# A change to a kernel

A Trainium2 kernel in raw Bass. Each change is traced through the code before it is run; then its result is given, and at the end why.

## The inputs

From the reference program:

~~~python
D_MODEL = 1024
BATCH = 1
SEQ = 1024
DEPTH = 1
DEC_BATCH = 8
DEC_SEQ = 4
PAST_LEN = 4096
PAGE_SIZE = 128
D_MIX = D_MODEL
HG_WIDTH = D_MIX // 2
HG_HEADS = 4
HG_DK = HG_WIDTH // HG_HEADS
HG_DV = HG_DK
HG_CHUNK = 64
NSA_WIDTH = D_MIX - HG_WIDTH
NSA_HEADS = 8
NSA_DK = NSA_WIDTH // NSA_HEADS
NSA_KV_HEADS = 2
NSA_GROUP = NSA_HEADS // NSA_KV_HEADS
CMP_STRIDE = 16
CMP_BLOCK = 32
CMP_PARTS = CMP_BLOCK // CMP_STRIDE
CMP_HIDDEN = 4 * NSA_DK
SLC_BLOCK = 64
SLC_TOPK = 16
WINDOW = 512
WIN_QBLOCK = 128
SLC_QBLOCK = 16
N_KV_SLOTS = 4
D_FF = 2816
CONV_W = 3
EPS = 1e-6
COL_KV = N_KV_SLOTS * NSA_KV_HEADS * NSA_DK
COL_WIN = 2 * NSA_KV_HEADS * NSA_DK
COL_GATE = 3 * NSA_HEADS
SPLITS = (HG_WIDTH, HG_WIDTH, HG_WIDTH, HG_WIDTH, NSA_WIDTH, COL_KV, COL_WIN, COL_GATE)
D_IN = 4 * HG_WIDTH + NSA_WIDTH + COL_KV + COL_WIN + COL_GATE
kernel_name = "hgrn2_nsa_convffn_hybrid_step"
_drawn_inputs = setup_inputs
def setup_inputs(seed: int = 0) -> dict:
    key = jax.random.key(seed)
    ks = jax.random.split(key, 24)
    f32 = jnp.float32
    nrm = lambda k, shape, scale=1.0: scale * jax.random.normal(k, shape, f32)
    n_pages = PAST_LEN // PAGE_SIZE
    n_used = DEC_BATCH * n_pages
    n_pool = n_used + n_used // 4
    win_len = min(WINDOW, PAST_LEN)
    page_table = jax.random.permutation(ks[3], n_pool)[:n_used].reshape(DEC_BATCH, n_pages).astype(jnp.int32)
    return {
        "x_prompt": nrm(ks[0], (BATCH, SEQ, D_MODEL)),
        "x_sample": nrm(ks[1], (DEC_BATCH, DEC_SEQ, D_MODEL)),
        "cache_nsa_kv": nrm(ks[2], (DEPTH, n_pool, PAGE_SIZE, N_KV_SLOTS, NSA_KV_HEADS, NSA_DK)),
        "cache_win_kv": nrm(ks[4], (DEPTH, DEC_BATCH, win_len, 2, NSA_KV_HEADS, NSA_DK)),
        "state_hgrn": nrm(ks[5], (DEPTH, DEC_BATCH, HG_HEADS, HG_DK, HG_DV), 0.3),
        "state_ffn_conv": nrm(ks[6], (DEPTH, DEC_BATCH, CONV_W - 1, D_FF)),
        "page_table": page_table,
        "norm1": 1.0 + nrm(ks[7], (DEPTH, D_MODEL), 0.05),
        "w_in": nrm(ks[8], (DEPTH, D_MODEL, D_IN), D_MODEL ** -0.5),
        "hg_lb_logits": nrm(ks[9], (DEPTH + 1, HG_WIDTH)),
        "hg_norm": 1.0 + nrm(ks[10], (DEPTH, HG_WIDTH), 0.05),
        "cmp_pe": nrm(ks[11], (DEPTH, 2, CMP_PARTS, CMP_STRIDE, NSA_DK), 0.5),
        "cmp_w1": nrm(ks[12], (DEPTH, 2, CMP_PARTS, CMP_STRIDE, NSA_DK, CMP_HIDDEN), (CMP_BLOCK * NSA_DK) ** -0.5),
        "cmp_w2": nrm(ks[13], (DEPTH, 2, CMP_HIDDEN, NSA_DK), CMP_HIDDEN ** -0.5),
        "w_out": nrm(ks[14], (DEPTH, D_MIX, D_MODEL), D_MIX ** -0.5),
        "norm2": 1.0 + nrm(ks[15], (DEPTH, D_MODEL), 0.05),
        "w_gate": nrm(ks[16], (DEPTH, D_MODEL, D_FF), D_MODEL ** -0.5),
        "w_val": nrm(ks[17], (DEPTH, D_MODEL, D_FF), D_MODEL ** -0.5),
        "conv_w": nrm(ks[18], (DEPTH, CONV_W, D_FF), CONV_W ** -0.5),
        "conv_b": nrm(ks[19], (DEPTH, D_FF), 0.02),
        "w_down": nrm(ks[20], (DEPTH, D_FF, D_MODEL), D_FF ** -0.5),
        "norm_f": 1.0 + nrm(ks[21], (D_MODEL,), 0.05),
    }
def setup_inputs(seed=0):
    import zlib
    import numpy as np
    out = dict(_drawn_inputs(seed))
    spreads = {}
    factors = {'conv_b': 5.743}
    for name, (base, spread) in spreads.items():
        noise = np.random.default_rng([zlib.crc32(name.encode()), seed]).standard_normal(out[name].shape)
        drawn = base * np.exp(spread * noise) if base else spread * noise
        out[name] = jnp.asarray(drawn.astype(out[name].dtype))
    for name, factor in factors.items():
        out[name] = (out[name] * factor).astype(out[name].dtype)
    return out
~~~

## The kernel

This version passes the check below. Parts that the changes do not touch are left out, as marked.

~~~python
from contextlib import ExitStack
import concourse.bass as bass
from concourse import mybir
F32 = mybir.dt.float32
F32R = mybir.dt.float32r
I32 = mybir.dt.int32
U32 = mybir.dt.uint32
ALU = mybir.AluOpType
ACT = mybir.ActivationFunctionType
AX = mybir.AxisListType
P = 128
D = 1024
# ... lines 13 to 17 left out
NT = T // P + 1
HGW = 512
# ... lines 20 to 40 left out
    def __init__(self, eng, sem, base=0):
        self.eng, self.sem, self.base, self.n = eng, sem, base, 0
# ... lines 43 to 52 left out
    at = np.arange(P + DT)
# ... lines 54 to 74 left out
def project_in(nc, io, keep, scratch, consts_sb):
    qh, fg, qn = keep["qh"], keep["fg"], keep["qn"]
    ident = consts_sb["ident"]
    GW = 256
    FM = [HGW, HGW + GW, 0, GW, 4 * HGW, 4 * HGW + GW]
    TM = [(2 * HGW + GW * i, GW, GW * i) for i in range(4)] + [(5 * HGW + GW * i, GW, 2 * HGW + GW * i) for i in range(2)]
    TM.append((6 * HGW, D_IN - 6 * HGW, 3 * HGW))
    GROUPS = [(c, GW) for c in FM] + [(c, w) for c, w, _ in TM]
# ... lines 83 to 88 left out
    for g in range(len(TM)):
        for t in range(NT):
            units.append(("tm", g, t, 0, TM[g][1]))
# ... lines 92 to 97 left out
    with ExitStack() as ctx:
        sb = lambda name, shape, dt=F32: ctx.enter_context(nc.sbuf_tensor(name, shape, dt))
        sem = lambda name: counted(ctx.enter_context(nc.semaphore(name)), consts_sb["used"][1])
# ... lines 101 to 121 left out
        xH, xL = two("xH", [P, KD, TOK]), two("xL", [P, KD, TOK])
        raw = sb("raw1", [P, KD, LW])
        wH, wL = two("wH1", [P, 2, KD, LW]), two("wL1", [P, 2, KD, LW])
        stage = sb("stage", [P, 4, LW])
        sq = stage[:].rearrange("p s n -> p (s n)")[:, 0:D]
        bank = [ctx.enter_context(nc.psum_tensor(f"pj{i}", [P, 512], F32)) for i in range(8)]
        x_in = [sem(f"p1_x_in{i}") for i in range(3)]
        xt_ready, low_added, w1H_ready = sem("p1_xt_ready"), sem("p1_low_added"), sem("p1_w1H_ready")
        ss_ready = sem("p1_ss_ready")
        root_ready = sem("p1_root_ready")
        rstd_ready = sem("p1_rstd_ready")
        xn_ready = sem("p1_xn_ready")
        xT_ready = sem("p1_xT_ready")
        xT_kept = sem("p1_xT_kept")
        g1_in = sem("p1_g1_in")
        w_in_s = consts_sb["soft"]["p1_w_in0"]
# ... lines 138 to 144 stand in the diff
        hq_out, qT_out = sem("p1_hq_out"), sem("p1_qT_out")
        page_in, pe_in, idx_step, pe_high = (sem(f"p1_{n}") for n in ("page_in", "pe_in", "idx_step", "pe_high"))
        def rows(t):
            return P if t < NT - 1 else DT
        def evacuate(eng, u, kind, g, a, n0, nw, copy, gate=None, lows=None):
            eng.wait_ge(unit_ready, u + 1)
            b = bank[u % 8]
            done = kept[on_act[u]]
            if kind == "fm" and g < 4:
                copy((fg, qh)[g // 2][:, 2 * (g % 2) + a, n0:n0 + nw], b[:, 0:nw]).then_inc(done, 1)
            elif kind == "fm":
                a += 2 * (g % 2)
                copy(qn[:, 2 * a, n0:n0 + nw], b[0:64, 0:nw])
                copy(qn[:, 2 * a + 1, n0:n0 + nw], b[64:128, 0:nw]).then_inc(done, 1)
            else:
                j = u - first_tm
                if j >= 4:
                    eng.wait_ge(stored[j % 4], 16 * (j // 4))
# ... lines 163 to 186 left out
        def _(sp):
# ... lines 188 to 198 left out
                             io["cmp_pe"][0, k].rearrange("q (s u) d -> (u d) q s", u=2), allow_slow_non_contiguous=True).then_inc(pe_in, 16)
            flat = io["page_table"].rearrange("b (h p) -> (b h) p", h=2)
            for c in range(8):
                sp.dma_start(page[c:P:8, :], flat.rearrange("n p -> p n"), allow_slow_non_contiguous=True).then_inc(page_in, 16)
            sp.dma_start(part4[:], io["c_part4"]).then_inc(page_in, 16)
            evacuated(sp, first_tm - 1)
            sp.dma_start(scratch["q_T"], qn[:]).then_inc(qT_out, 16)
            for j in range(NT * len(TM)):
                u = first_tm + j
                g, t = units[u][1], units[u][2]
                w, c0 = TM[g][1], TM[g][2]
                sp.wait_ge(kept[on_act[u]], nth[u])
                sp.dma_start(scratch["z_tok"][t * P:t * P + rows(t), c0:c0 + w],
                             stage[0:rows(t), j % 4, 0:w]).then_inc(stored[j % 4], 16)
                if g == 3 and t < HH:
                    sp.wait_ge(a_ready, t + 1)
# ... lines 215 to 222 stand in the diff
        @block.gpsimd
        def _(pool):
            for j, (c, w) in enumerate(GROUPS):
                if j >= 1:
                    pool.wait_ge(wL_ready, j)
                pool.dma_start(raw[:, :, 0:w], io["w_in"][0].rearrange("(k p) n -> p k n", p=P)[:, :, c:c + w]).then_inc(w_in_s, 16)
                if j == after_fm(2):
                    pool.wait_ge(qT_out, 16)
                    pool.wait_ge(idx_step, 4)
                    for i in range(2):
                        for half in range(2):
                            nc.gpsimd.indirect_dma_start(keep["X"][i][:, half].rearrange("p t n -> p (t n)"), None, cache,
                                                         bass.IndirectOffsetOnAxis(ap=idx[:, half, i:i + 1], axis=0)).then_inc(x_in3[i], 16)
                if j == after_fm(5):
                    pool.wait_ge(hq_out, 16 * 3 * HH)
                    for k in range(2):
                        for q in range(2):
                            pool.dma_start(keep["w1"][:, :, k, q], io["cmp_w1"][0, k, q].rearrange("(s u) d h -> (u d) s h", u=2)
                                           ).then_inc(consts_sb["soft"]["p3_w1_in"], 16)
# ... lines 242 to 244 left out
        def _(act):
# ... lines 246 to 288 left out
            def block_weights_high(s):
                if s == 0:
                    act.wait_ge(consts_sb["soft"]["p3_w1_in"], 64)
                nc.scalar.copy(keep["w1H"][:, s].rearrange("p k q h -> p (k q h)"), keep["w1"][:, s].rearrange("p k q h -> p (k q h)")
                               ).then_inc(w1H_ready, 1)
# ... lines 294 to 308 left out
        def _(dve):
# ... lines 310 to 377 left out
            for u, (kind, g, a, n0, nw) in enumerate(units):
# ... lines 379 to 386 left out
                if (kind, g, a) in block_weights:
                    s = block_weights.index((kind, g, a))
                    dve.wait_ge(w1H_ready, s + 1)
                    nc.vector.tensor_tensor(keep["w1L"][:, s].rearrange("p k q h -> p (k q h)"), keep["w1"][:, s].rearrange("p k q h -> p (k q h)"),
                                            keep["w1H"][:, s].bitcast(F32).rearrange("p k q h -> p (k q h)"), ALU.subtract)
# ... lines 392 to 438 left out
def prompt_attention(nc, io, keep, scratch, consts_sb):
# ... lines 440 to 490 left out
    with ExitStack() as ctx:
        sb = lambda name, shape, dt=F32: ctx.enter_context(nc.sbuf_tensor("a4_" + name, shape, dt))
        sem = lambda name: ctx.enter_context(nc.semaphore("p4_" + name))
# ... lines 494 to 537 left out
        def _(sp):
            for h in range(R):
# ... lines 540 to 542 left out
                if h == 1:
                    for b in range(DB // 2):
                        for g in range(NG):
                            tok = T + DS * (DB // 2 + b)
                            dst = scratch["o_mix"][tok:tok + DS, HGW + 256 * g:HGW + 256 * g + 256]
                            sp.dma_start(dst.rearrange("t (r d) -> t r d", d=DK), keep["ob"][32 * b + 16 * g:32 * b + 16 * g + 16, 1, :]
                                         ).then_inc(consts_sb["soft"]["p7_o_out"], 16)
            sp.wait_ge(consts_sb["soft"]["p7_o_out"], 256)
            sp.wait_ge(kT_ready, 4)
            sp.wait_ge(vL_ready, 2)
            for k in range(4):
                sp.dma_start(keep["w5a"][:, k], io["w_out"][0, k * P:(k + 1) * P, :]).then_inc(consts_sb["soft"]["p5_w_in0"], 16)
            for a in range(NG * NQ):
# ... lines 556 to 559 left out
                if a == NQ:
                    sp.wait_ge(s_ready, units[NU // 2].fill0)
                    for k in range(4):
                        sp.dma_start(keep["w5b"][:, k], io["w_out"][0, (4 + k) * P:(5 + k) * P, :]).then_inc(consts_sb["soft"]["p5_w_in1"], 16)
                if a == NQ + 4:
                    sp.wait_ge(qL_ready, R)
                    for t in range(2):
                        sp.wait_ge(oT_out[t], 16 * (NQ // 2 + 1))
                        rows = slice(t * P, t * P + P)
                        done = consts_sb["soft"][f"p5_front_in{t}"]
# ... lines 570 to 593 left out
        def _(act):
# ... lines 595 to 606 left out
            def probabilities(u, b):
# ... lines 608 to 616 left out
                for i, h in enumerate(heads_of(u, b)):
                    c = place(u, i)
                    nc.scalar.activation(Pr_of(u)[:, h, 0:u.w], ps[(u.fill0 + b) % 2][:, c:c + u.w], ACT.Exp,
                                         bias=nm[:, u.n, h:h + 1], accum_out=den[:, u.n, h:h + 1]).then_inc(e_ready, 1)
# ... lines 621 to 748 left out
        def _(pe):
# ... lines 750 to 756 left out
            def scores(u, b):
# ... lines 758 to 761 left out
                for i, h in enumerate(heads_of(u, b)):
                    c0 = place(u, i)
                    if u.kind == CMP:
                        nc.tensor.matmul(s[:, c0:c0 + 512], eye[:], cmask[:], start=True, stop=True)
                        for t in range(NQ):
                            for part, keys in enumerate((KCH, KCL)):
                                last = nc.tensor.matmul(s[:, c0 + CB * t:c0 + CB * t + CB], Q[u.g][:, h, t * P:t * P + P], keys[:, u.g, :],
# ... lines 769 to 843 left out
def project_out(nc, io, keep, scratch, consts_sb):
    ident, hf = consts_sb["ident"], keep["hf"]
    with ExitStack() as ctx:
        sb = lambda name, shape: ctx.enter_context(nc.sbuf_tensor("a5_" + name, shape, F32))
        sem = lambda name: ctx.enter_context(nc.semaphore("p5_" + name))
# ... lines 849 to 856 left out
        to = [ctx.enter_context(nc.psum_tensor(f"to{i}", [P, 4, P], F32)) for i in range(2)]
        py = [ctx.enter_context(nc.psum_tensor(f"py{i}", [P, 512], F32)) for i in range(4)]
        th = [ctx.enter_context(nc.psum_tensor(f"th{i}", [P, 4, P], F32)) for i in range(2)]
        soft = consts_sb["soft"]
        w_in = [soft["p5_w_in0"], soft["p5_w_in1"]]
        wH_ready, wL_ready, oL_ready = sem("wH_ready"), sem("wL_ready"), sem("oL_ready")
        g2_in, x1_out = sem("g2_in"), [soft["p5_x1_out0"], soft["p5_x1_out1"]]
# ... lines 864 to 872 left out
        rs = keep["hg_ss"]
# ... lines 874 to 882 left out
        def arrived(eng, t):
            if t < FRONT:
                eng.wait_ge(soft[f"p5_front_in{t}"], 48)
# ... lines 886 to 888 left out
        def _(sp):
# ... lines 890 to 907 left out
            sp.dma_start(keep["raw"][:], io["w_gate"][0].rearrange("(k p) n -> p k n", p=P)[:, :, 0:2 * P]).then_inc(soft["p6_wu_in0"], 16)
# ... lines 909 to 938 left out
        def _(act):
# ... lines 940 to 957 left out
            for t in range(NT):
# ... lines 959 to 983 left out
                if t == 8:
                    act.wait_ge(y_ready, 2 * NT)
                    act.wait_ge(soft["p6_wu_in0"], 16)
# ... lines 987 to 1117 left out
def feed_forward(nc, io, keep, scratch, consts_sb):
# ... lines 1119 to 1172 left out
    with ExitStack() as ctx:
        sb = lambda name, shape, dt=F32: ctx.enter_context(nc.sbuf_tensor("a6_" + name, shape, dt))
        sem = lambda name: ctx.enter_context(nc.semaphore("p6_" + name))
# ... lines 1176 to 1190 left out
        S = sb("S", [P, 2, 4, P])
# ... lines 1192 to 1211 left out
        soft = consts_sb["soft"]
        wu_in = [soft[f"p6_wu_in{a}"] for a in range(2)]
        wd_in = [soft[f"p6_wd_in{i}"] for i in range(RING)]
        front_ready = [sem(f"front_in{j}") for j in range(NGR)]
        a_in = [None, soft["p6_a_in1"], soft["p6_a_in2"]]
# ... lines 1217 to 1771 left out
def select(nc, io, keep, scratch, consts_sb):
    ident = consts_sb["ident"]
    z = scratch["z_tok"]
    NS = 8
# ... lines 1776 to 1778 left out
    with ExitStack() as ctx:
        sb = lambda name, shape, dt=F32: ctx.enter_context(nc.sbuf_tensor("a5_" + name, shape, dt))
        sem = lambda name: counted(ctx.enter_context(nc.semaphore("p7_" + name)), consts_sb["used"][7])
# ... lines 1782 to 1795 left out
        new_tok, qblk, gates = keep["new_tok"], keep["qblk"], keep["gates_s"]
# ... lines 1797 to 1832 left out
        front_in, blocks_front = consts_sb["soft"]["p7_front_in"], consts_sb["soft"]["p7_blocks_in"]
        kv_in, kw_in = ([sem(f"{n}{i}") for i in range(2)] for n in ("kv_in", "kw_in"))
        rs_step, rs_root = sem("rs_step"), sem("rs_root")
        rs = keep["hg_ss"]
        v_in = [consts_sb["soft"][f"p7_v_in{i}"] for i in range(3)]
# ... lines 1838 to 1845 left out
        o_out = consts_sb["soft"]["p7_o_out"]
        pt_kept = [sem("pt_kept_dve"), sem("pt_kept_act")]
        kc_clear, kcH_ready, kc_ready = (sem(n) for n in ("kc_clear", "kcH_ready", "kc_ready"))
        mask_in, four_in = consts_sb["soft"]["p7_mask_in"], consts_sb["soft"]["p7_four_in"]
# ... lines 1850 to 1909 left out
        def _(act):
# ... lines 1911 to 1922 left out
            def block_exps(G):
# ... lines 1924 to 1926 left out
                nc.scalar.activation(Pc[:, 0:NCD - 1], sc[G][:, 0:NCD - 1], ACT.Exp, bias=col[:, G, 0:1], scale=SCALE,
                                     accum_out=col[:, G, 1:2]).then_inc(c_exp, 1)
            def window_exps(G):
                act.wait_ge(w_max, G + 1)
                nc.scalar.activation(Sw[:, G, :], Sw[:, G, :], ACT.Exp, bias=col[:, G, 2:3], scale=SCALE,
                                     accum_out=col[:, G, 3:4]).then_inc(w_exp, 1)
            def probabilities(G):
                act.wait_ge(m_ready, G + 1)
                for i in range(4):
# ... lines 1936 to 1938 left out
                    nc.scalar.activation(piece, piece, ACT.Exp, bias=col[:, G, 4:5], scale=SCALE, accum_out=den[:, G, i:i + 1]).then_inc(e_ready, 1)
# ... lines 1940 to 2124 left out
        def _(pe):
# ... lines 2126 to 2133 left out
            def window_score(G):
                pe.wait_ge(kw_kept, NB * G + NB)
                for b in range(NB * G, NB * G + NB):
                    r = 32 * (b % NB)
                    last = nc.tensor.matmul(sw[G][r:r + 32, :], qblk[:, b, :], KwT[b % NB // 2][:, b % 2, :], start=True, stop=True)
                last.then_inc(sw_ready, 1)
            def small_scores(G):
# ... lines 2141 to 2144 left out
                for b in range(NB * G, NB * G + NB):
                    r = 32 * (b % NB)
                    nc.tensor.matmul(sc[G][r:r + 32, 0:256], qblk[:, b, :], kvc[:, b, 0:256], start=True, stop=True)
                for a in range(2):
                    for b in range(NB * G, NB * G + NB):
                        r = 32 * (b % NB)
                        last = nc.tensor.matmul(sc[G][r:r + 32, 256 + DS * a:260 + DS * a], qblk[:, b, :], knT[:, a, DS * b:DS * b + DS], start=True, stop=True)
# ... lines 2152 to 2268 left out
def compress_and_scan(nc, io, keep, scratch, consts_sb):
# ... lines 2270 to 2272 left out
    NS = 8
# ... lines 2274 to 2279 left out
    with ExitStack() as ctx:
        sb = lambda name, shape, dt=F32: ctx.enter_context(nc.sbuf_tensor("a3_" + name, shape, dt))
        sem = lambda name: counted(ctx.enter_context(nc.semaphore("p3_" + name)), consts_sb["used"][3])
# ... lines 2283 to 2285 left out
        w1, w1L, w1H = keep["w1"], keep["w1L"], keep["w1H"]
        X.append(sb("X2", [P, 2, 4, 512]))
        XP = X[2][:].rearrange("p h (i t) n -> p (h i) (t n)", i=2).rearrange("p i (t n) -> p i t n", t=4)
        SPLIT = 6
        XTH, XTL = (sb(n, [P, 2, 2, NG, 258], F32R) for n in ("XTH", "XTL"))
        KTH, KTL = (sb(n, [P, 2, 512], F32R) for n in ("KTH", "KTL"))
        qpH, qpL = (sb(n, [P, 2, 7 * 32], F32R) for n in ("qpH", "qpL"))
        hs = sb("hs", [P, 2, 2, NG, 256])
        w2 = sb("w2", [P, 2, 2, DK])
        bias = sb("bias", [P, 4])
        brow = sb("brow", [2, 512])
        prow = sb("prow", [P, 2, 256])
        ones = sb("ones", [2, 2])
        pe2, idx = keep["pe2"], keep["idx"]
        qblk = keep["qblk"]
# ... lines 2301 to 2312 left out
        attT = sb("attT", [P, 2, P])
# ... lines 2314 to 2316 left out
        S = sb("S", [P, 2, P])
# ... lines 2318 to 2324 left out
        hg = ctx.enter_context(nc.psum_tensor("chg", [P, 512], F32))
# ... lines 2326 to 2328 left out
        x_in = [consts_sb["soft"][f"p3_x_in{i}"] for i in range(3)]
        row_ready, row_kept, bias_ready, bias_kept, q_ready = (sem(n) for n in ("row_ready", "row_kept", "bias_ready", "bias_kept", "q_ready"))
        xt_clear = sem("xt_clear")
        w1H_ready, w1L_ready = sem("w1H_ready"), sem("w1L_ready")
# ... lines 2333 to 2342 left out
        sx_in0, sx_in1 = (consts_sb["soft"][f"p7_sx_in{i}"] for i in range(2))
# ... lines 2344 to 2364 left out
        LAST = NS * NU
        PAIRS = NS * DB
# ... lines 2367 to 2446 left out
        def _(sp):
# ... lines 2448 to 2481 left out
            def first_scores():
# ... lines 2483 to 2488 left out
                for b in range(DB // 2):
                    sp.dma_start(keep["room0"][32 * b:32 * b + 32, 0:PAST].rearrange("r (s x) -> r s x", s=NS),
                                 scratch["s_x"][b].rearrange("s r x -> r s x")).then_inc(sx_in0, 16)
            def second_scores():
# ... lines 2493 to 2498 left out
                for b in range(DB // 2):
                    sp.dma_start(keep["room1"][32 * b:32 * b + 32, 0:PAST].rearrange("r (s x) -> r s x", s=NS),
                                 scratch["s_x"][DB // 2 + b].rearrange("s r x -> r s x")).then_inc(sx_in1, 16)
            def third_values():
                sp.wait_ge(mm_ready, 2 * (PAIRS + 4))
                for i in range(3):
                    sp.wait_ge(v_out[i], 16 * len(range(i, TILES, 3)))
                sp.dma_start(keep["room2"][:], scratch["v_s"][0, 2]).then_inc(consts_sb["soft"]["p7_v_in2"], 16)
            def first_values(c):
                sp.wait_ge(mm_ready, (2 * (PAIRS + 6), 2 * LAST)[c])
                sp.dma_start(keep["V7"][c][:], scratch["v_s"][0, c]).then_inc(consts_sb["soft"][f"p7_v_in{c}"], 16)
            def first_blocks():
                sp.wait_ge(s_ready, PAIRS)
                for i in range(2):
                    sp.wait_ge(c_out[i], 16 * (DB // 4))
                sp.dma_start(keep["kvc"][:, 0:DB // 2], scratch["kvc"][0:DB // 2].rearrange("b p x -> p b x")
                             ).then_inc(consts_sb["soft"]["p7_blocks_in"], 16)
            def scores(n):
                sp.wait_ge(s_kept, n + 1)
                sp.dma_start(scratch["s_x"][n // 2, 4 * (n % 2):4 * (n % 2) + 4].rearrange("s r x -> (s r) x"), sx[:, n % 2, :]).then_inc(s_out2[n % 2], 16)
# ... lines 2519 to 2524 stand in the diff
            sp.dma_start(tokb[:], io["c_tokb"]).then_inc(hc_in, 16)
            sp.dma_start(normw[:], io["hg_norm"].to_broadcast([P, HGW])).then_inc(hc_in, 16)
            for g in range(NG):
                sp.dma_start(q_raw[DK * g:DK * g + DK], scratch["q_T"][:, R * g:R * g + R, T:TOK]).then_inc(q_in, 16)
            for n in range(1, 4):
                chunk_in(n)
            state_in(0)
            for dst, src in ((keep["new_tok"][:], z[T:TOK, 1280:1792]), (keep["gates_s"][:], z[T:TOK, 1792:1816]),
                             (keep["gates_p"][:], z[0:T, 1792:1816].rearrange("(t p) n -> p t n", p=P))):
                sp.dma_start(dst, src).then_inc(consts_sb["soft"]["p7_front_in"], 16)
            sp.dma_start(w2[:], io["cmp_w2"][0].rearrange("k (h p) d -> p k h d", p=P)).then_inc(w_in, 16)
            for j in range(2):
                values(j)
            for at in range(LAST):
                u, s = at // NS, at % NS
                if at == NS:
# ... lines 2541 to 2586 left out
        def _(act):
            flat = lambda x, s: x[:, s].rearrange("p k q h -> p (k q h)")
            def exponentials(n):
                r = unit(n)[2]
                act.wait_ge(sub_ready, n + 1)
                if n >= 2:
                    act.wait_ge(o_kept, n - 1)
                    act.wait_ge(s_ready2, states(n - 2))
                    if decode(n - 2):
                        act.wait_ge(d_kept, 2 * ((n - 2) // NH1) + 2)
                ls = levels(n)
                w = W[:, n % 2, ls[0][0]:NL, 0:r]
                nc.scalar.activation(w, w, ACT.Exp)
                nc.scalar.activation(EA[:, n % 2, 0:r], akq[:, n % 4, 0, 0:r], ACT.Exp)
                nc.scalar.activation(KE[:, n % 2, 0:r], KE[:, n % 2, 0:r], ACT.Exp).then_inc(exp_ready, 1)
            def squares(n):
                r = unit(n)[2]
                act.wait_ge(o_kept, n + 1)
                nc.scalar.activation(osq[0:r], ob[0:r, n % 3], ACT.Square, accum_out=keep["hg_ss"][0:r, n % NH1, n // NH1:n // NH1 + 1]).then_inc(sq_ready, 1)
            def hidden(u, k):
                act.wait_ge(mm_ready, 2 * (NS * u + NS - 1) + k + 1)
                if u == 0:
                    act.wait_ge(bias_kept, 1)
# ... lines 2610 to 2614 left out
                for m in range(2):
                    last = nc.scalar.activation(hs[:, k, m, :, :], ph[2 * k + m][:].rearrange("p (g n) -> p g n", g=NG),
                                                ACT.Silu, bias=bias[:, 2 * k + m:2 * k + m + 1])
                last.then_inc(hs_ready, 1)
            def hidden_prompt(k):
                act.wait_ge(rows_turned, k + 1)
                for m in range(2):
                    last = nc.scalar.activation(hs[:, k, m, :, 0:NCP], ph[2 * k + 1][:, P * m:P * m + P].rearrange("p (g n) -> p g n", g=NG),
                                                ACT.Silu, bias=bias[:, 2 * k + m:2 * k + m + 1])
# ... lines 2624 to 2629 left out
            def high_parts(at, k):
                u, s = at // NS, at % NS
                act.wait_ge(t_ready[k], at + 1)
                if at >= 2:
                    act.wait_ge(mm_ready, 2 * (at - 2) + k + 1)
                for g in range(NG):
                    for a in range(2):
                        nc.scalar.copy(turned(XTH, u, s, k, g, a), split(bank(at, k)[:], u, k, g, a)).then_inc(h_ready, 1)
            def keys_high(at):
                if at >= PAIRS:
                    return
                act.wait_ge(t_ready[2], at + 1)
                if at >= 2:
                    act.wait_ge(s_ready, at - 1)
                nc.scalar.copy(KTH[:, at % 2, :], bank(at, 2)[:]).then_inc(kh_ready, 1)
            act.wait_ge(xt_clear, 1)
            high_parts(0, 0)
            act.wait_ge(consts_sb["soft"]["p3_w1_in"], 64)
# ... lines 2648 to 2655 stand in the diff
                    keep_scores(2 * u)
                elif u >= 1 and s == 0:
                    keep_scores(2 * u - 1)
                for k in range(2):
                    if at + 1 < LAST:
                        high_parts(at + 1, k)
                    if s == NS - 1:
                        hidden(u, k)
                keys_high(at + 1)
                if at % 2 == 0 and at // 2 + 1 < NN:
                    exponentials(at // 2 + 1)
                if at % 2 == 1:
                    squares(at // 2)
            for k in range(2):
                hidden_prompt(k)
        @block.vector
        def _(dve):
            forget(dve, consts_sb["used"][1])
            flat = lambda x, s: x[:, s].rearrange("p k q h -> p (k q h)")
            def weigh(n):
                r = unit(n)[2]
                k, q = akq[:, n % 4, 2, 0:r], akq[:, n % 4, 1, 0:r]
                dve.wait_ge(exp_ready, n + 1)
                for l, half in levels(n):
                    w = halves(W[:, n % 2, l, 0:r], half)
                    nc.vector.tensor_tensor(w[:, :, 0:half], w[:, :, 0:half], halves(k, half)[:, :, 0:half], ALU.mult)
                    nc.vector.tensor_tensor(w[:, :, half:], w[:, :, half:], halves(q, half)[:, :, half:], ALU.mult)
                nc.vector.tensor_tensor(KE[:, n % 2, 0:r], KE[:, n % 2, 0:r], k, ALU.mult)
                last = nc.vector.tensor_tensor(QA[:, n % 2, 0:r], EA[:, n % 2, 0:r], q, ALU.mult)
                if decode(n):
                    last.then_inc(qa_step, 1)
                    dve.wait_ge(qa_step, n // NH1 + 1)
                    last = nc.vector.tensor_tensor(QAm[:], QA[:, n % 2, 0:r].unsqueeze(1).to_broadcast([P, DB, DT]), tokb[:], ALU.mult)
                last.then_inc(w_ready, 1)
            posts = Steps(dve, post_step)
            def pairs(n):
                dve.wait_ge(a_done, n + 1)
                if decode(n):
                    nc.vector.tensor_copy(KEtd[:], hg[0:DT, P:2 * P])
                    posts(nc.vector.tensor_tensor(prod[0:DT, 0:3, :], hg[0:DT, 0:96].rearrange("p (l t) -> p l t", l=3), hmask[0:DT, 3:6, :], ALU.mult))
                    nc.vector.tensor_reduce(attTd[:], prod[0:DT, 0:3, :].rearrange("p l t -> p t l"), AX.X, ALU.add).then_inc(a_kept, 1)
                    return
                t = attT[:, n % 2, :]
                posts(nc.vector.tensor_tensor(prod[:], hg[:, 0:192].rearrange("p (l t) -> p l t", l=6), hmask[:], ALU.mult))
                nc.vector.tensor_copy(t[0:64, 64:P], hg[0:64, 192 + 64:192 + P])
                for b in range(2):
                    nc.vector.tensor_copy(t[64 * b:64 * b + 32, 64 * b + 32:64 * b + 64], hg[64 * b:64 * b + 32, 192 + 64 * b + 32:192 + 64 * b + 64])
                nc.vector.tensor_copy(KEt[:, n % 2, :], hg[:, 320:448])
# ... lines 2704 to 2707 left out
            def results(n):
# ... lines 2709 to 2713 left out
                nc.vector.tensor_copy(ob[0:r, n % 3], hg[0:r, at:at + P]).then_inc(o_kept, 1)
                if k == 0:
                    if h >= 2:
                        dve.wait_ge(s_out, 16 * (h - 1))
                    nc.vector.tensor_copy(S[:, h % 2, :], hg[:, P:2 * P]).then_inc(s_ready2, 1)
                elif k < NC:
                    s = S[:, h % 2, :]
                    nc.vector.scalar_tensor_tensor(s, s, EA[:, n % 2, P - 1:P], hg[:, P:2 * P], ALU.mult, ALU.add).then_inc(s_ready2, 1)
            def decoded(n, half):
                h = n // NH1
                dve.wait_ge(d_done, 2 * h + half + 1)
                for b in range(4 * half, 4 * half + 4):
                    last = nc.vector.scalar_tensor_tensor(S0[:, b, :], S0[:, b, :], EA[:, n % 2, DS * b + DS - 1:DS * b + DS],
                                                          hg[:, P * (b % 4):P * (b % 4) + P], ALU.mult, ALU.add)
# ... lines 2728 to 2737 left out
            def low_parts(at, k):
                u, s = at // NS, at % NS
                for g in range(NG):
                    dve.wait_ge(h_ready, 8 * at + 4 * k + 2 * g + 2)
                    for a in range(2):
                        hi = turned(XTH, u, s, k, g, a)
                        last = nc.vector.tensor_tensor(turned(XTL, u, s, k, g, a), split(bank(at, k)[:], u, k, g, a), hi.bitcast(F32), ALU.subtract)
                last.then_inc(l_ready, 1)
            def keys(at):
                if at >= PAIRS:
                    return
                dve.wait_ge(kh_ready, at + 1)
                nc.vector.tensor_tensor(KTL[:, at % 2, :], bank(at, 2)[:], KTH[:, at % 2, :].bitcast(F32), ALU.subtract).then_inc(kt_ready, 1)
            def block_maxima(G, at):
                dve.wait_ge((sx_in0, sx_in1)[G], 64)
                x = keep[f"room{G}"][:, 0:PAST].rearrange("p (sa hj c) -> p hj sa c", hj=64, c=4)
                nc.vector.tensor_reduce(keep["bm"][:, G, at], x[:, at], AX.XY, ALU.max)
            def queries(u):
                if u >= 2:
                    dve.wait_ge(s_ready, NS * (u - 1))
                nc.vector.tensor_copy(qpH[:, u % 2, 96:128], qblk[:, u, :]).then_inc(qp_ready, 1)
                dve.wait_ge(qp_ready, 2 * u + 1)
# ... lines 2760 to 2782 stand in the diff
                                             q_raw[DK * g:DK * g + DK].rearrange("p r (b t) -> p r b t", t=DS))
            last.then_inc(q_ready, 1)
# ... lines 2785 to 2803 stand in the diff
                if at % 2 == 0:
                    pairs(n)
                    if at == LAST - 2:
                        block_maxima(0, slice(16, 32))
                        for i in range(2):
                            block_maxima(1, slice(16 * i, 16 * i + 16))
                    if decode(n):
                        results(n)
                else:
                    if decode(n):
                        for half in range(2):
                            if at == LAST - 1:
                                block_maxima(half, slice(32, 48))
                            decoded(n, half)
                        if n + 1 < NN:
                            weigh(n + 1)
                    else:
                        if n + 1 < NN:
                            weigh(n + 1)
# ... lines 2823 to 2829 left out
        def _(pe):
            def turn(at, kind):
                u, s = at // NS, at % NS
# ... lines 2833 to 2848 left out
            def project(at, k):
                u, s = at // NS, at % NS
                n = 256 if u < DB else NCP
                pe.wait_ge(l_ready, 2 * at + k + 1)
                if u >= 1 and s == 0:
                    pe.wait_ge(hs_ready, 2 * (u - 1) + k + 1)
                for m in range(2 if u < DB else 1):
                    out = ph[2 * k + m][:].rearrange("p (g n) -> p g n", g=NG)
                    for q in range(2):
                        for part, (w, x) in enumerate(((w1H, XTH), (w1L, XTH), (w1H, XTL))):
                            flags = {"start": s + q + part == 0, "stop": s == NS - 1 and q == 1 and part == 2}
                            if u < DB:
                                last = nc.tensor.matmul(out[:, :, 0:n], w[:, s, k, q, m * P:(m + 1) * P], x[:, s % 2, k, :, q:q + n], **flags)
                            else:
                                last = nc.tensor.matmul(ph[2 * k][:, 0:256], x[:, s % 2, k].rearrange("p g n -> p (g n)")[:, q:q + P], w[:, s, k, q, :], **flags)
                last.then_inc(mm_ready, 1)
# ... lines 2865 to 2869 left out
            def score(at):
                u, s = at // NS, at % NS
# ... lines 2872 to 2883 left out
                for part, (q, keys) in enumerate(((qpH, KTH), (qpL, KTH), (qpH, KTL))):
                    last = nc.tensor.matmul(st[:], q[:, u % 2, at0:at0 + P], keys[:, at % 2, :], start=(s % 4 + part == 0), stop=(s % 4 == 3 and part == 2))
                last.then_inc(s_ready, 1)
            def blocks(u):
                n = 256 if u < DB else NCP
                pe.wait_ge(hs_ready, 2 * u + 1)
                if u == 0:
                    pe.wait_ge(w_in, 16)
                if u < DB:
                    pe.wait_ge(s_kept, min(2 * u + 3, 2 * DB))
                else:
                    pe.wait_ge(c_kept, DB)
                for g in range(NG):
                    out = st[DK * g:DK * g + DK, 0:n] if u < DB else st[0:DK, DK * g:DK * g + NCP]
                    for m in range(2):
                        last = nc.tensor.matmul(out, w2[:, 0, m, :], hs[:, 0, m, g, 0:n], start=(m == 0), stop=(m == 1))
                last.then_inc(c_ready, 1)
                pe.wait_ge(hs_ready, 2 * u + 2)
                for t in range(2 if u < DB else 1):
                    w = min(P, n)
                    for g in range(NG):
                        for m in range(2):
# ... lines 2906 to 2913 stand in the diff
                        for q in range(2):
# ... lines 2915 to 2921 stand in the diff
                    last = nc.tensor.matmul(hg[:, 2 * c:2 * c + 2], brow[:, P * c:P * c + P], ones[:], start=True, stop=True)
                last.then_inc(bias_ready, 1)
            def levels_in(n):
                pe.wait_ge(w_ready, n + 1)
                if n == 0:
                    pe.wait_ge(bias_kept, 1)
                else:
                    pe.wait_ge(o_kept, n)
                    pe.wait_ge(s_ready2, states(n - 1))
                    if decode(n - 1):
                        pe.wait_ge(d_kept, 2 * ((n - 1) // NH1) + 2)
            def decode_products(n):
                r = unit(n)[2]
                w = W[:, n % 2]
                k, q = akq[:, n % 4, 2, 0:r], akq[:, n % 4, 1, 0:r]
                levels_in(n)
                for i in range(2):
                    nc.tensor.matmul(hg[0:DT, 32 * i:32 * i + 32], w[:, 5 + i, 0:r], w[:, 5 + i, 0:r], start=True, stop=True)
                nc.tensor.matmul(hg[0:DT, 64:96], k, q, start=True, stop=True)
                nc.tensor.transpose(hg[0:DT, P:2 * P], KE[:, n % 2, 0:r], ident[:]).then_inc(a_done, 1)
            def wide_products(n):
                w = W[:, n % 2]
                levels_in(n)
                nc.tensor.matmul(hg[0:64, 192 + 64:192 + P], w[:, 0, 0:64], w[:, 0, 64:P], start=True, stop=True)
                for b in range(2):
                    c = 64 * b
                    nc.tensor.matmul(hg[c:c + 32, 192 + c + 32:192 + c + 64], w[:, 1, c:c + 32], w[:, 1, c + 32:c + 64], start=True, stop=True)
            def small_products(n, levels):
                w = W[:, n % 2]
                k, q = akq[:, n % 4, 2], akq[:, n % 4, 1]
                for i in levels:
                    for b in range(4):
                        x = slice(32 * b, 32 * b + 32)
                        left, right = (k[:, x], q[:, x]) if i == 5 else (w[:, 2 + i, x], w[:, 2 + i, x])
                        nc.tensor.matmul(hg[x, 32 * i:32 * i + 32], left, right, start=True, stop=True)
            def turn_keys(n):
                nc.tensor.transpose(hg[:, 320:448], KE[:, n % 2, :], ident[:]).then_inc(a_done, 1)
            def outputs(n):
# ... lines 2960 to 2962 left out
                if decode(n):
                    out = hg[0:DT, 256:384]
                    pe.wait_ge(s0_in, 16 * (h + 1))
                    nc.tensor.matmul(out, attTd[:], v, start=True, stop=False)
                    for b in range(DB):
                        last = nc.tensor.matmul(out, QAm[:, b, :], S0[:, b, :], start=False, stop=(b == DB - 1))
                    last.then_inc(b_done, 1)
                    return
                nc.tensor.matmul(hg[:, 0:P], attT[:, n % 2, :], v, start=True, stop=(c == 0))
                if c > 0:
                    nc.tensor.matmul(hg[:, 0:P], QA[:, n % 2, :], S[:, h % 2, :], start=False, stop=True)
                nc.tensor.matmul(hg[:, P:2 * P], KEt[:, n % 2, :], v, start=True, stop=True).then_inc(b_done, 1)
            def new_states(n, half):
                h = n // NH1
                pe.wait_ge(o_kept, n + 1)
                pe.wait_ge(vs_ready, h + 1)
                if half == 1:
                    pe.wait_ge(d_kept, 2 * h + 1)
# ... lines 2981 to 2994 stand in the diff
                chunk = at % 2 == 0 and not decode(n)
                if chunk and n >= 1:
# ... lines 2997 to 3002 stand in the diff
                score(at)
                if chunk:
                    if n == 0:
                        wide_products(n)
                    small_products(n, (4, 5) if n >= 1 else range(6))
                    turn_keys(n)
                elif at % 2 == 0:
                    decode_products(n)
                elif decode(n):
                    new_states(n, 0)
                else:
                    outputs(n)
                if decode(n):
                    if at % 2 == 0:
                        outputs(n)
# ... lines 3018 to 3023 left out
def hybrid_step(nc, io):
    with ExitStack() as ctx:
# ... lines 3026 to 3028 left out
            "q_T": nc.dram_tensor("q_T", [64, NH, TOK], F32).ap(),
            "x1": nc.dram_tensor("x1", [TOK, D], F32).ap(),
            "o_T": nc.dram_tensor("o_T", [HGW, T], F32).ap(),
            "o_mix": nc.dram_tensor("o_mix", [TOK, D], F32).ap(),
            "s_x": nc.dram_tensor("s_x", [DB, 8, 32, 512], F32).ap(),
            "v_s": nc.dram_tensor("v_s", [2, 4, P, DB // 2, 2, 4, P], F32).ap(),
            "a_T": nc.dram_tensor("a_T", [FF // P, P, TOK], F32).ap(),
            "hq": nc.dram_tensor("hq", [3, HH, P, TOK], F32).ap(),
            "kvc": nc.dram_tensor("kvc", [DB, P, 512], F32).ap(),
        }
        consts = {"ident": sb("ident", [P, P]), "in": ctx.enter_context(nc.semaphore("ident_in"))}
        with nc.Block() as block:
            @block.sync
            def _(sp):
                sp.dma_start(consts["ident"][:], io["c_ident"]).then_inc(consts["in"], 16)
                sp.wait_ge(consts["in"], 16)
# ... lines 3045 to 3051 stand in the diff
            keep["kcT_p"] = mid.enter_context(nc.sbuf_tensor("kcT_p", [DK, NG, NCP - 1], F32))
            keep["vc_p"] = mid.enter_context(nc.sbuf_tensor("vc_p", [NCP - 1, NG, DK], F32))
            with ExitStack() as views:
                keep["bm"] = views.enter_context(nc.sbuf_tensor("bm7", [P, 2, 64], F32))
            keep["pe2"] = mid.enter_context(nc.sbuf_tensor("pe2", [P, 32, 2], F32R))
            keep["idx"] = mid.enter_context(nc.sbuf_tensor("idx", [P, 2 * DB, 4], U32))
            with ExitStack() as later:
                with ExitStack() as raw:
                    keep["room0"] = raw.enter_context(nc.sbuf_tensor("room0", [P, PAST + DS], F32))
                    keep["room1"] = raw.enter_context(nc.sbuf_tensor("room1", [P, PAST + DS], F32))
                    keep["room2"] = raw.enter_context(nc.sbuf_tensor("room2", [P, DB // 2, 2, 4, P], F32))
                keep["X"] = [later.enter_context(nc.sbuf_tensor(f"X{i}", [P, 2, 4, 512], F32)) for i in range(2)]
                later.enter_context(nc.sbuf_tensor("behind_X", [P, 16], F32))
                with ExitStack() as raw:
                    keep["w1"] = raw.enter_context(nc.sbuf_tensor("w1", W1_SHAPE, F32))
                keep["w1L"], keep["w1H"] = (later.enter_context(nc.sbuf_tensor(n, W1_SHAPE, F32R)) for n in ("w1L", "w1H"))
            with ExitStack() as views:
                views.enter_context(nc.sbuf_tensor("before_kvc", [P, 32816], F32))
                keep["kvc"] = views.enter_context(nc.sbuf_tensor("kvc_front", [P, DB, 512], F32))
            keep["V7"] = []
            for i, before in enumerate((18384, 26576)):
                with ExitStack() as views:
                    views.enter_context(nc.sbuf_tensor(f"before_V{i}", [P, before], F32))
                    keep["V7"].append(views.enter_context(nc.sbuf_tensor(f"V7_{i}", [P, DB // 2, 2, 4, P], F32)))
            with ExitStack() as views:
                views.enter_context(nc.sbuf_tensor("before_tail", [P, 51560], F32))
                keep["qblk"] = views.enter_context(nc.sbuf_tensor("qblk", [P, DB, 32], F32))
                keep["new_tok"] = views.enter_context(nc.sbuf_tensor("new_tok", [DT, 512], F32))
                keep["gates_s"] = views.enter_context(nc.sbuf_tensor("gates_s", [DT, 24], F32))
# ... lines 3081 to 3177 left out
~~~

## The check

Each version is built for the chip and then run in the instruction-level simulator with its race detector on. The run must end, and the outputs must be finite and agree with the reference within bounds. A version can fail by a data race, a semaphore race, a deadlock, NaN or inf, wrong values, a read of memory that it has not written, or a refusal by the build. The simulator fills memory that was never written with NaN and refuses most reads of bytes that still belong to an earlier tile.

## Change 1, to the kernel above

~~~diff
--- before.py
+++ after.py
@@ -138,7 +138,7 @@
         xH_ready, wH_ready, wL_ready = sem("p1_xH_ready"), sem("p1_wH_ready"), sem("p1_wL_ready")
         unit_ready = sem("p1_unit_ready")
         kept = [sem("p1_kept_dve"), sem("p1_kept_act")]
-        stored = [sem(f"p1_stored{i}") for i in range(4)]
+        stored = [consts_sb["soft"][f"p1_stored{i}"] for i in range(4)]
         cached = consts_sb["soft"]["p1_cached"]
         lg_in, lb_step, lexp_ready, lb_ready = sem("p1_lg_in"), sem("p1_lb_step"), sem("p1_lexp_ready"), sem("p1_lb_ready")
         sig_ready, f_ready, logf_ready, a_ready = sem("p1_sig_ready"), sem("p1_f_ready"), sem("p1_logf_ready"), sem("p1_a_ready")
@@ -215,8 +215,6 @@
                     sp.wait_ge(sig_ready, 2 * HH + t + 1)
                     for x, src in enumerate((fg, qh, kk)):
                         sp.dma_start(scratch["hq"][x, t], src[:, t, :]).then_inc(hq_out, 16)
-            for i in range(4):
-                sp.wait_ge(stored[i], 16 * len(range(i, NT * len(TM), 4)))
             sp.wait_ge(hq_out, 16 * 3 * HH)
         cache = io["cache_nsa_kv"][0].rearrange("n (c t) s g d -> (n c) (t s g d)", t=4)
         x_in3 = [consts_sb["soft"][f"p3_x_in{i}"] for i in range(2)]
@@ -2519,6 +2517,8 @@
             def blocks_out(u):
                 sp.wait_ge(c_kept, u + 1)
                 sp.dma_start(scratch["kvc"][u], kvc[:, u % 2, :]).then_inc(c_out[u % 2], 16)
+            for i in range(4):
+                sp.wait_ge(consts_sb["soft"][f"p1_stored{i}"], 16 * len(range(i, NT * 7, 4)))
             chunk_in(0)
             sp.dma_start(hmask[:], io["c_hmask"]).then_inc(hc_in, 16)
             sp.dma_start(rowsel[:], io["c_rowsel"]).then_inc(hc_in, 16)
@@ -2648,8 +2648,8 @@
             for s in range(SPLIT, NS):
                 nc.scalar.copy(flat(w1H, s), flat(w1, s)).then_inc(w1H_ready, 1)
             high_parts(0, 1)
+            exponentials(0)
             keys_high(0)
-            exponentials(0)
             for at in range(LAST):
                 u, s = at // NS, at % NS
                 if u < DB and s == 4:
@@ -2760,23 +2760,25 @@
                 nc.vector.tensor_tensor(qpL[:, u % 2, 96:128], qblk[:, u, :], qpH[:, u % 2, 96:128].bitcast(F32), ALU.subtract).then_inc(qp_ready, 1)
             nc.vector.memset(XTH[:, :, :, :, 256:].bitcast(F32), 0.0)
             nc.vector.memset(XTL[:, :, :, :, 256:].bitcast(F32), 0.0).then_inc(xt_clear, 1)
+            nc.vector.memset(attT[:], 0.0)
+            nc.vector.memset(keep["hg_ss"][:], 1.0)
+            nc.vector.memset(ones[:], 1.0)
+            nc.vector.memset(qpH[:].bitcast(F32), 0.0)
+            nc.vector.memset(qpL[:].bitcast(F32), 0.0)
             dve.wait_ge(xt_clear, 1)
             low_parts(0, 0)
             for s in range(SPLIT, NS):
                 dve.wait_ge(w1H_ready, s - SPLIT + 1)
                 nc.vector.tensor_tensor(flat(w1L, s), flat(w1, s), flat(w1H, s).bitcast(F32), ALU.subtract).then_inc(w1L_ready, 1)
-            nc.vector.memset(attT[:], 0.0)
-            nc.vector.memset(keep["hg_ss"][:], 1.0)
-            nc.vector.memset(ones[:], 1.0)
-            nc.vector.memset(qpH[:].bitcast(F32), 0.0)
-            nc.vector.memset(qpL[:].bitcast(F32), 0.0)
-            nc.vector.memset(qblk[:], 0.0).then_inc(q_ready, 1)
-            dve.wait_ge(q_ready, 1)
             low_parts(0, 1)
-            keys(0)
             dve.wait_ge(row_ready, 1)
             nc.vector.tensor_copy(brow[:, 0:256], hg[0:2, 0:256])
             nc.vector.tensor_copy(brow[:, 256:512], st[0:2, 0:256]).then_inc(row_kept, 1)
+            keys(0)
+            for i in range(4):
+                dve.wait_ge(consts_sb["soft"][f"p1_stored{i}"], 16 * len(range(i, NT * 7, 4)))
+            nc.vector.memset(qblk[:], 0.0).then_inc(q_ready, 1)
+            dve.wait_ge(q_ready, 1)
             dve.wait_ge(q_in, 32)
             for g in range(NG):
                 last = nc.vector.tensor_copy(qblk[DK * g:DK * g + DK, :, 16 * g:16 * g + 16].rearrange("p b (t r) -> p r b t", r=R),
@@ -2785,19 +2787,21 @@
             dve.wait_ge(q_ready, 2)
             for u in range(2):
                 queries(u)
-            dve.wait_ge(bias_ready, 1)
-            nc.vector.tensor_copy(bias[:], hg[:, 0:8].rearrange("p (c x) -> p c x", x=2)[:, :, 0]).then_inc(bias_kept, 1)
-            weigh(0)
             dve.wait_ge(hc_in, 64)
             for at in range(LAST):
                 u, s = at // NS, at % NS
                 n = at // 2
                 if at + 1 < LAST:
                     low_parts(at + 1, 0)
+                if at == 0:
+                    weigh(0)
                 if u >= 1 and s == 4:
                     keep_blocks(u - 1)
                 if at + 1 < LAST:
                     low_parts(at + 1, 1)
+                    if at == 0:
+                        dve.wait_ge(bias_ready, 1)
+                        nc.vector.tensor_copy(bias[:], hg[:, 0:8].rearrange("p (c x) -> p c x", x=2)[:, :, 0]).then_inc(bias_kept, 1)
                     keys(at + 1)
                 if 1 <= u < DB - 1 and s == 1:
                     queries(u + 1)
@@ -2906,8 +2910,8 @@
                             last = nc.tensor.matmul(st[0:w, 256 + P * t + DK * g:256 + P * t + DK * g + DK], hs[:, 1, m, g, t * P:t * P + w],
                                                     w2[:, 1, m, :], start=(m == 0), stop=(m == 1))
                 last.then_inc(c_ready, 1)
-            def bias_rows():
-                for s in range(NS):
+            def bias_rows(steps):
+                for s in steps:
                     if s >= SPLIT:
                         pe.wait_ge(w1L_ready, s - SPLIT + 1)
                     for k, row in enumerate((hg, st)):
@@ -2915,7 +2919,8 @@
                             for part, w in enumerate((w1H, w1L)):
                                 last = nc.tensor.matmul(row[0:2, 0:256], pe2[:, 16 * k + 8 * q + s, :], w[:, s, k, q, :],
                                                         start=(q + s + part == 0), stop=(q == 1 and s == NS - 1 and part == 1))
-                last.then_inc(row_ready, 1)
+                if s == NS - 1:
+                    last.then_inc(row_ready, 1)
             def bias_column():
                 pe.wait_ge(row_kept, 1)
                 for c in range(4):
@@ -2981,14 +2986,16 @@
                 nc.tensor.matmul(hg[:], KEtd[:], vsel[:, 4 * half:4 * half + 4, :].rearrange("p b v -> p (b v)"), start=True, stop=True).then_inc(d_done, 1)
             for kind in range(2):
                 turn(0, kind)
-            bias_rows()
+            bias_rows(range(SPLIT))
+            project(0, 0)
+            bias_rows(range(SPLIT, NS))
             turn(0, 2)
-            bias_column()
             for at in range(LAST):
                 u, s = at // NS, at % NS
                 n = at // 2
                 turn(at + 1, 0)
-                project(at, 0)
+                if at >= 1:
+                    project(at, 0)
                 if u >= 1 and s == 4:
                     blocks(u - 1)
                 turn(at + 1, 1)
@@ -2997,6 +3004,8 @@
                     wide_products(n)
                     small_products(n, (0, 1))
                 project(at, 1)
+                if at == 0:
+                    bias_column()
                 if chunk and n >= 1:
                     small_products(n, (2, 3))
                 turn(at + 1, 2)
@@ -3045,7 +3054,7 @@
         consts["soft"] = {n: ctx.enter_context(nc.semaphore(n)) for n in (
             "p1_w_in0", "p1_cached", "p3_w1_in", "p3_x_in0", "p3_x_in1", "p3_x_in2", "p3_x_in3", "p5_w_in0", "p5_w_in1", "p5_x1_out0",
             "p5_x1_out1", "p6_wd_in0", "p6_wd_in1", "p6_wd_in2", "p6_wd_in3", "p6_wd_in4", "p6_wd_in5", "p7_v_in0", "p7_v_in1", "p7_v_in2", "p7_o_out", "p6_wu_in0", "p6_wu_in1", "p7_mask_in", "p7_four_in", "p7_sx_in0", "p7_sx_in1",
-            "p5_front_in0", "p5_front_in1", "p7_front_in", "p7_blocks_in", "p6_a_in1", "p6_a_in2")}
+            "p1_stored0", "p1_stored1", "p1_stored2", "p1_stored3", "p5_front_in0", "p5_front_in1", "p7_front_in", "p7_blocks_in", "p6_a_in1", "p6_a_in2")}
         consts["used"] = {1: [], 3: [], 7: []}
         keep = {"hg_ss": sb("hg_ss", [P, NT, HH])}
         with ExitStack() as mid:
~~~

### Trace

1. The diff, hunk by hunk.
   - `stored` becomes four entries of `consts_sb["soft"]`.
   - Phase 1's SP loses its closing waits on `stored`.
   - Phase 3's SP gains those waits before `chunk_in(0)`.
   - ACT runs `exponentials(0)` before `keys_high(0)`.
   - DVE: memsets of `attT`, `hg_ss`, `ones`, `qpH`, `qpL` move up. `keys(0)` moves behind the `brow` copies. Four stored waits precede the `qblk` memset.
   - DVE: `weigh(0)` and the `bias` copy move into trip `at == 0`.
   - `bias_rows` takes a range, and `row_ready` rises only when `s == NS - 1`.
   - PE: `project(0, 0)` goes between the two parts of `bias_rows`. `bias_column()` goes behind `project(0, 1)`.
   - Four names join the soft tuple.

2. Do the counts agree? SEQ is 1024, so NT = 9. `TM` has 4 + 2 + 1 = 7 entries, giving 63 stores. `len(range(i, 63, 4))` is 16, 16, 16, 15, so the waits are for 256, 256, 256 and 240. The literal 7 in phase 3 equals `len(TM)`, and each wait asks for the complete total. The Trainium skill's page on DMA says only the full count means all data landed; these waits meet that.

3. Can a clear hit `stored` while DMAs still increment it? DVE begins phase 3 with `forget(dve, consts_sb["used"][1])`. Phase 1's `sem` lambda hands `used[1]` to `counted`. The soft names come from a plain `nc.semaphore(n)`, outside that list, and each name is in the tuple before its first lookup. The late increments therefore have no visible clear to race with. Inside phase 1, `eng.wait_ge(stored[j % 4], 16 * (j // 4))` keeps its values, and one slot has one store in flight: store j+4 follows an evacuation that waited for store j.

4. Does anything read `z_tok` too early? The printed SP reads of `z[T:TOK, ...]` and `z[0:T, ...]`, and `chunk_in` and `values`, are issued after the four new waits on the same sequencer. Phase 3's GpSimd code is left out, so any read there cannot be judged.

5. Does anything overwrite `stage` while its last stores read it? `LW` must hold 3352 - 3072 = 280 columns, so `stage` takes at least 4 * 280 * 4 = 4480 bytes per partition, and it follows phase 1's large buffers. `qblk` sits behind `before_tail`, 51560 * 4 = 206240 bytes above its base, near the top of SBUF. `new_tok` and `gates_s` come behind it. DVE waits on all four semaphores immediately before `nc.vector.memset(qblk[:], 0.0)`, and SP has waited before the DMAs into `new_tok` and `gates_s`. Phase 3's early writes include `XTH`, `XTL`, `attT`, `qpH`, `qpL`, `ones` and `brow`. Their absolute addresses depend on omitted allocations. The printed placement puts the tail buffers highest; an overlap of `stage` with a lower one remains possible but is not shown.

6. Are the moved memsets ordered with readers? `ones` is read by `bias_column`, behind `row_kept`, a later DVE increment. `attT` is next written by DVE in `pairs(0)` and read by PE in `outputs`. `qpH` and `qpL` are partly rewritten in `queries`, whose `qp_ready` comes later. `hg_ss` is written by ACT in `squares` behind `o_kept`, also later on DVE. The skill describes VectorE as a strict FIFO, and each of those increments sits many instructions behind the memset.

7. Does splitting `bias_rows` break accumulation? `start` is true only for q = s = part = 0, once in `hg` and once in `st`. `project(0, 0)` starts groups in `ph[0]` and `ph[1]`, separate PSUM tensors. The skill says `first_mm` clears only the bank it writes, so the open row groups survive. `stop` comes at s = 7. After `range(SPLIT)` s is 5, so there is no increment; after 6 and 7, `row_ready` rises once on the final `st` matmul.

8. Are the operands of `project(0, 0)` ready? It waits for `l_ready` 1, from `low_parts(0, 0)`. That follows `h_ready` 2 and 4, and ACT wrote those high parts after `xt_clear`, so the edge columns at 256 are zero. It uses `w1H` and `w1L` slice 0, which lies below SPLIT = 6 and is not produced by the phase 3 copies. `bias_rows(range(SPLIT))` has already used that slice. Slices 6 and 7 still have the `w1L_ready` waits before PE reads them.

9. Do the new orders close a cycle at the beginning? `ph` takes four banks, `hg` and `st` two, leaving room for two turning banks across three kinds. Suppose `turn(0, 2)` needs `low_parts(0, 0)`, `turn(1, 0)` needs `low_parts(0, 1)`, and `turn(1, 1)` needs `keys(0)`; the turn body is left out, so this is the strict reading.
   - DVE gives `l_ready` 1, `w1L_ready` 1 and 2, then `l_ready` 2, and only then waits for `row_ready`. PE reaches it with just those.
   - DVE copies rows, raises `row_kept`, then waits in `keys(0)` for `kh_ready` 1. ACT first needs `sub_ready` 1 for `exponentials(0)`. No printed DVE line produces it; the producer is unseen, presumably GpSimd fed by `chunk_in(0)`. SP issues that once the phase 1 stores land. No printed edge returns to DVE's `keys(0)`.
   - PE's `turn(0, 2)` precedes the loop and does not wait for the row copies.

10. First trip. PE does `turn(1, 0)`, `turn(1, 1)`, `project(0, 1)` with `l_ready` 2, then `bias_column` with `row_kept` 1. DVE, after `keys(0)`, waits for the stores, `q_in`, and `hc_in` 64, all SP DMAs. Then `low_parts(1, 0)` wants `h_ready` 10 and 12, given by ACT's `high_parts(1, 0)` after `turn(1, 0)`. `weigh(0)` wants `exp_ready` 1, already due. `low_parts(1, 1)` follows, then `bias_ready` 1, due from PE. `keys(1)` wants `turn(1, 2)`, which PE issues after `bias_column` and which needs at most `l_ready` 3. `score(0)` follows the queries. The trip drains.

11. Is `hg` or `st` overwritten too soon? `bias_column` writes `hg[:, 0:8]` after `row_kept`, attached to the second copy out. `score(0)` writes `st` behind that same wait in PE order. `wide_products(0)` writes `hg` after `pe.wait_ge(bias_kept, 1)` in `levels_in`. ACT's first `hidden` also waits for `bias_kept`. None of these printed accesses meet in one bank unordered.

12. Middle and last trips. At `at = 4`, `project(at, 0)` runs through `if at >= 1`, as it does at LAST - 1. Only at 0 is it skipped, having run once already, so `mm_ready` still counts two per trip and waits such as `2 * (PAIRS + 4)` hold. `weigh(n + 1)` is unchanged, and `w_ready` rises once for n = 0.

13. Four more semaphores live in later phases, while phase 1 keeps its number. The full total cannot be formed from printed lines.

14. Weighing: no printed line yields a fault. The riskiest access is the `qblk` memset over bytes that the last `z_tok` stores may read; the four DVE waits just before it close that. Remaining doubt lies in the address of `stage` against the early phase 3 writes, the producer of `sub_ready`, and the semaphore total. The forecast is a pass.

Verdict before the run: it passes the check (chance of passing: 77 in 100).

### Result

The version passed the check. It also gave the right result on a Trainium2 chip.

## Why change 1 passed

A near version failed with a data race:

~~~text
RaceCondition: Single-core race (core 0)
WRITE(qblk) without proper synchronization with prior op READ(stage) that updates p1_stored0 to 256, but this WRITE only waited on p1_stored0 >= 240. The prior op is SDMA packets on HWDGE queue of SP (qSPDynamicHW) engines 0,1,2,3,4,5,6,7,8,9,10,11,12,13,14,15 (#97 on engine 0).
Prior Instruction I-242 :  SP DMACopy wait:S[p1_kept_dve]>=42 out=[dt.float32@z_tok_set+1396224:[[1816, 128], [1, 280]]] in=[dt.float32@stage_set:[[1120, 128], [1, 280]]] queue=qSPDynamicHW mode=Copy oob_is_err=True cce_op=AluOpType.bypass single_packet=False ant_dge_precooked=True  update:S[p1_stored0]+=16
[cut]
~~~

From that version to this one:

~~~diff
--- before.py
+++ after.py
@@ -2766,7 +2766,5 @@
             nc.vector.memset(qpH[:].bitcast(F32), 0.0)
             nc.vector.memset(qpL[:].bitcast(F32), 0.0)
-            nc.vector.memset(qblk[:], 0.0).then_inc(q_ready, 1)
             dve.wait_ge(xt_clear, 1)
-            dve.wait_ge(q_ready, 1)
             low_parts(0, 0)
             for s in range(SPLIT, NS):
@@ -2778,4 +2776,8 @@
             nc.vector.tensor_copy(brow[:, 256:512], st[0:2, 0:256]).then_inc(row_kept, 1)
             keys(0)
+            for i in range(4):
+                dve.wait_ge(consts_sb["soft"][f"p1_stored{i}"], 16 * len(range(i, NT * 7, 4)))
+            nc.vector.memset(qblk[:], 0.0).then_inc(q_ready, 1)
+            dve.wait_ge(q_ready, 1)
             dve.wait_ge(q_in, 32)
             for g in range(NG):
~~~

The fragile place is `qblk`. It is allocated behind `before_tail`, at bytes that overlap phase 1's `stage`. The change drops the waits on `stored` that ended phase 1's SP code, so the last stores from `stage` to `z_tok` may still be reading when phase 3 starts. In this version the DVE loop of four waits, `16 * len(range(i, NT * 7, 4))`, giving 256, 256, 256 and 240, directly before `nc.vector.memset(qblk[:], 0.0)`, asks for all of these stores before the memset.

The near version had that memset ahead of `low_parts(0, 0)` with no such waits. The message names the pair: WRITE(qblk) against READ(stage) by I-242. Its offset 1396224 is row 768, column 1536, so g = 6, t = 6, j = 60: the sixteenth and last store on `p1_stored0`, raising it to 256. The write was ordered only behind 240, which is the slot-reuse wait `16 * (j // 4)` for j = 60.

In the kernel before the change, SP's end-of-phase waits covered every store. The deciding rule comes from the message and from the skill's DMA page: only the full count shows that a DMA has finished. Soft semaphores also stay out of `used[1]`, which `forget` receives.

The trace in hindsight. The forecast was right. Step 5 decided it, together with the counts of step 2: it set `stage` against the bytes of `qblk` and closed the overlap with the four DVE waits. Recounted: 63 stores, `LW` 280 (the message's 1120 is 4 * 280), 4480 bytes, 206240 bytes. Step 9 rested on left-out code for the body of `turn` and for the producer of `sub_ready`; step 4 left phase 3's GpSimd reads open, and step 13 the semaphore total. The pass settles for the simulator and build that no deadlock arises, that the semaphores suffice, and that no early phase 3 write races with the last stores. The chip run gave right values, which does not prove every ordering there.

To carry over. When a phase-end wait for DMA stores is moved into the next phase, find each new buffer that shares bytes with the stores' source, and check that its first writer is ordered behind the full final count on every semaphore of the stores that read those bytes, since the slot-reuse waits stop one store short.
